# A change to a kernel

A Trainium2 kernel in raw Bass. Each change is traced through the code before it is run; then its result is given, and at the end why.

## The inputs

From the reference program:

~~~python
D_MODEL = 1024
BATCH = 1
SEQ = 1024
DEPTH = 2
GRID_W = 64
CTX_LEN = 256
EPS = 1e-6
F_GROUPS = 4
F_GDIM = 64
F_WIDTH = F_GROUPS * F_GDIM
NA_HEADS = 8
HEAD_DIM = 64
NA_WIDTH = NA_HEADS * HEAD_DIM
NA_WIN_R = 8
NA_WIN_C = 16
ATTN_SCALE = HEAD_DIM ** -0.5
ROPE_BASE = 10000.0
ROPE_HALF = HEAD_DIM // 2
ROPE_PER_AXIS = HEAD_DIM // 4
CONV_WIDTH = 256
CONV_K = 3
N_BRANCH = 3
COL_F = 0
COL_Q = COL_F + F_WIDTH
COL_K = COL_Q + NA_WIDTH
COL_V = COL_K + NA_WIDTH
COL_CX = COL_V + NA_WIDTH
COL_CB = COL_CX + CONV_WIDTH
COL_CC = COL_CB + CONV_WIDTH
COL_G = COL_CC + CONV_WIDTH
IN_WIDTH = COL_G + N_BRANCH * D_MODEL
N_EXPERTS = 16
N_GROUPS = 4
EXPERTS_PER_GROUP = N_EXPERTS // N_GROUPS
TOPK_GROUPS = 1
TOP_K = 2
D_EXPERT = 512
MOE_BLOCK = 128
kernel_name = 'hybrid_fourier_na_conv_grouped_moe_dit'
_drawn_inputs = setup_inputs
def setup_inputs(seed: int = 0) -> dict:
    key = jax.random.key(seed)
    ks = jax.random.split(key, 24)
    D = D_MODEL
    def nrm(k, shape, scale):
        return jax.random.normal(k, shape, jnp.float32) * scale
    return {
        'x': nrm(ks[0], (BATCH, SEQ, D), 1.0),
        'c': nrm(ks[1], (BATCH, D), 1.0),
        'ctx': nrm(ks[2], (BATCH, CTX_LEN, D), 1.0),
        'c_ctx': nrm(ks[3], (D,), 1.0),
        'ada_w': nrm(ks[4], (DEPTH, D, 6 * D), 0.5 * D ** -0.5),
        'ada_b': nrm(ks[5], (DEPTH, 6 * D), 0.02),
        'norm1_g': 1.0 + nrm(ks[6], (DEPTH, D), 0.05),
        'w_in': nrm(ks[7], (DEPTH, D, IN_WIDTH), D ** -0.5),
        'qn_g': 1.0 + nrm(ks[8], (DEPTH, HEAD_DIM), 0.05),
        'kn_g': 1.0 + nrm(ks[9], (DEPTH, HEAD_DIM), 0.05),
        'rpb': nrm(ks[10], (DEPTH, NA_HEADS, 2 * NA_WIN_R - 1, 2 * NA_WIN_C - 1), 0.2),
        'conv_w': nrm(ks[11], (DEPTH, CONV_K, CONV_WIDTH), CONV_K ** -0.5),
        'w_f': nrm(ks[12], (DEPTH, F_WIDTH, D), F_WIDTH ** -0.5),
        'w_na': nrm(ks[13], (DEPTH, NA_WIDTH, D), NA_WIDTH ** -0.5),
        'w_cv': nrm(ks[14], (DEPTH, CONV_WIDTH, D), CONV_WIDTH ** -0.5),
        'w_o': nrm(ks[15], (DEPTH, D, D), D ** -0.5),
        'norm2_g': 1.0 + nrm(ks[16], (DEPTH, D), 0.05),
        'router_w': nrm(ks[17], (D, N_EXPERTS), D ** -0.5),
        'router_b': nrm(ks[18], (N_EXPERTS,), 0.01),
        'w1': nrm(ks[19], (DEPTH, N_EXPERTS, D, D_EXPERT), D ** -0.5),
        'w3': nrm(ks[20], (DEPTH, N_EXPERTS, D, D_EXPERT), D ** -0.5),
        'w2': nrm(ks[21], (DEPTH, N_EXPERTS, D_EXPERT, D), D_EXPERT ** -0.5),
    }
def setup_inputs(seed=0):
    import zlib
    import numpy as np
    out = dict(_drawn_inputs(seed))
    spreads = {}
    factors = {'qn_g': 5.909, 'kn_g': 5.512, 'rpb': 6.499}
    for name, (base, spread) in spreads.items():
        noise = np.random.default_rng([zlib.crc32(name.encode()), seed]).standard_normal(out[name].shape)
        drawn = base * np.exp(spread * noise) if base else spread * noise
        out[name] = __import__('jax').numpy.asarray(drawn.astype(out[name].dtype))
    for name, factor in factors.items():
        out[name] = (out[name] * factor).astype(out[name].dtype)
    return out
~~~

## The kernel

This version passes the check below. Parts that the changes do not touch are left out, as marked.

~~~python
import concourse.bass as bass
from concourse import mybir
from contextlib import ExitStack
import numpy as np
F32 = mybir.dt.float32
F32R = mybir.dt.float32r
I32 = mybir.dt.int32
ALU = mybir.AluOpType
ACT = mybir.ActivationFunctionType
AX = mybir.AxisListType
P = 128
D = 1024
# ... lines 13 to 77 left out
def hybrid_backbone(nc, a, out):
    with ExitStack() as es:
# ... lines 80 to 113 left out
        names = {"stage": 0, "used": 0, "pool": 0}
        def sem(name):
            n = names["used"]
            names["used"] += 1
# ... lines 118 to 152 left out
        for n, (stage, args) in enumerate(stages):
            names.update(stage=n, used=0)
# ... lines 155 to 161 left out
PLAN_USED = 96
# ... lines 163 to 185 left out
def apart(eng, passed):
    eng.sem_inc(passed, 1)
# ... lines 188 to 249 left out
def arrive_and_project(s, layer, last):
# ... lines 251 to 325 left out
    with nc.Block() as block:
        @block.sync
        def _(sp):
# ... lines 329 to 351 left out
            else:
                used = sp.value_load(s["plan"][0:1, PLAN_USED:PLAN_USED + 1], min_val=1, max_val=48)
                sp.wait_ge(s["y_added"], used // 2 * 32 + 48)
                apart(sp, s_go)
# ... lines 356 to 770 left out
def conv_branch(s, layer, last):
# ... lines 772 to 795 left out
    s_x, s_g, s_u, s_y = sem("conv_x"), sem("conv_gate"), sem("conv_u"), sem("conv_y")
# ... lines 797 to 804 left out
    with nc.Block() as block:
# ... lines 806 to 821 left out
        def _(pe):
            turn = None
            for n, (j, (t0, tn, _)) in enumerate(work):
                if n == 0:
                    continue
                if n >= 2:
                    pe.wait_ge(s_g, n - 1)
# ... lines 829 to 851 left out
        def _(act):
            for k in range(KD):
                act.activation(whi[1][:, k], wb[:, 1, k], ACT.Copy).then_inc(s_whi, 1)
            for n, (j, (t0, tn, _)) in enumerate(work):
# ... lines 856 to 860 left out
                act.activation(YC[:, j, t0:t0 + tn], banks[3 * (n % 2) + 1][:, 0:tn], ACT.Copy).then_inc(s_g, 1)
            act.wait_ge(s_g, len(work))
        @block.vector
        def _(dve):
# ... lines 865 to 881 left out
            for n, (j, (t0, tn, off)) in enumerate(work):
# ... lines 883 to 899 left out
                for t0, tn, off in segs:
# ... lines 901 to 910 left out
                    dve.wait_ge(s_g, n + 1)
# ... lines 912 to 915 left out
def fourier_branch(s, layer, last):
# ... lines 917 to 933 left out
    with nc.Block() as block:
# ... lines 935 to 1033 left out
    to = attention_inputs(s)[2][(pair * 6 + k) % 3]
# ... lines 1035 to 1037 left out
def attention(s, layer, last):
# ... lines 1039 to 1095 left out
    with nc.Block() as block:
# ... lines 1097 to 1367 left out
def gates_and_merge(s, layer, last):
# ... lines 1369 to 1434 left out
    with nc.Block() as block:
# ... lines 1436 to 1638 left out
        def _(pool):
            def clear():
                if ada:
                    pool.wait_ge(s_rs, 32)
                pool.memset(zeros, 0.0).then_inc(s_zero, 1)
            def body(i, b, final, modulate):
                for n, (q, span) in enumerate(work):
                    if q == 0:
                        continue
                    t0, tn = spans[span]
                    c = b * 2 * NS + n - NS
                    pool.wait_ge(s_pr, i * U + (b * U + n + 4))
                    pool.wait_ge(s_mg, i * (2 * NS) + (c + 2))
                    to = MERGED[:, bass.ds(i + b, 1), t0:t0 + tn].rearrange("p o n -> p (o n)")
                    apart(pool, s_pool)
                    pool.tensor_tensor(to, to, prod[c % 2][:, 0:tn], ALU.add).then_inc(s_mg, 1)
            pool.sem_inc(s_mg, 2)
            chunks(pool, body, None, clear)
            pool.wait_ge(s_mg, 2 + KD * NS * 2)
def broadcast_columns(s, pe, columns, bank):
    for j, col in enumerate(columns):
        mm = pe.matmul(bank[:, j * P:(j + 1) * P], col.broadcast_to([P, P]), s["ident"][:], start=True, stop=True)
    return mm
def mix_and_route(s, layer, last):
    nc, sem, place, vec, mod, banks, part = (s[k] for k in ("nc", "sem", "place", "vec", "mod", "banks", "part"))
    NQ = NTX if last else NT
    NW = 1 if last else 2
    MERGED, MLO, MHI = merged_rows(s, last), part(A_R, KD, SEQ if last else TOK), part(A_H, NT, KD, P)
    at = A_R + KD * TOK
    wo = [place(A_ATT, KD, 512), place(at, KD, 512)]
    wlo = [part(A_ATT, KD, 512), part(at, KD, 512)]
    whi = [part(A_ATT + 4096, KD, 512), part(at + 4096, KD, 512)]
    g1 = place(A_ATT + 8192, 2, D)
    X, H2 = [place(i * D, D) for i in range(3)], [place((3 + i) * D, D) for i in range(3)]
    mul, add = place(6 * D, 2, D), place(8 * D, 2, D)
    HT2 = [place(A_H + t * D, KD, P) for t in range(NQ)]
    junk = [place(A_H + t * D, D) for t in range(NQ)]
    at = A_R + KD * TOK + 8192
    tmp = [place(at + i * 512, 512) for i in range(2)]
    at += D
    rw = place(at, KD, RW)
    rt = place(at + KD * RW, RT_TOTAL)
    ones = place(at + KD * RW + RT_TOTAL, P)
    at += KD * RW + RT_TOTAL + P
    tri, thr, iota = rt[:, RT_TRI:RT_TRI + P], rt[:, RT_THR:RT_THR + NT], rt[:, RT_IOTA:RT_IOTA + EXP]
    desc, start = rt[:, RT_DESC:RT_DESC + EXP], rt[:, RT_START:RT_START + EXP]
    upto, row = rt[:, RT_UPTO:RT_UPTO + EXP], rt[:, RT_ROW:RT_ROW + 1]
    fold = rt[:, RT_FOLD:RT_FOLD + EXP]
    free = [at]
    def cell(*dims):
        at, size = free[0], int(np.prod(dims))
        free[0] += (size + 7) // 8 * 8
        return place(at, *dims)
    S, M, OH = ([cell(*dims) for _ in range(2)] for dims in ((2, EXP), (2, EXP), (2, 2 * EXP)))
    MS = [cell(EXP) for _ in range(2)]
    SB, T1, T2 = cell(2, EXP), cell(2, EXP), cell(2, 2 * EXP)
    hi, both, top, mark = cell(8, 2), cell(8, 2), cell(8), cell(8)
    one, wd, fd = cell(2), cell(2, 2), cell(2, 2)
    sq, root, rstd, sqh = cell(NT), cell(NT), cell(NT), cell(4)
    nb, acc, nbr, cmp, cols, before = cell(8), cell(EXP), cell(EXP), cell(EXP), cell(8), cell(EXP)
    parts = [cell(P) for _ in range(2)]
    info, infof = s["info"], s["info"][:].bitcast(F32)
    dest, plan = s["dest"], s["plan"]
    s_w = [sem(f"w_o_loaded_{i}") for i in range(2)]
    s_xl, s_xst, s_hst = ([sem(f"{name}_{i}") for i in range(3)] for name in ("x_loaded", "x_stored", "h2_stored"))
    s_ld, s_init = sem("constants_loaded"), sem("slots_emptied")
    s_whi, s_wlo, s_mhi, s_mlo = sem("weights_hi"), sem("weights_lo"), sem("merged_hi"), sem("merged_lo")
    s_g1, s_rows, s_one = [sem(f"g1_rows_{w}") for w in range(2)], [sem(f"norm_rows_{w}") for w in range(2)], sem("ones")
    s_mm, s_t, s_x = sem("out_product"), sem("gated_out"), sem("x_updated")
    s_sq, s_rt, s_r, s_a, s_h2 = sem("squares2"), sem("root2"), sem("rstd2"), sem("rows_scaled2"), sem("h2_ready")
    s_half = sem("half_square")
    s_tn, s_tc, s_lg, s_sg = sem("h2_turned"), sem("h2_turned_copied"), sem("logits"), sem("router_scores")
    s_c, s_m, s_wt = sem("routing_step"), sem("chosen"), sem("weights_known")
    s_ms = sem("chosen_before")
    s_pt, s_ptc = sem("logit_parts"), sem("logit_parts_copied")
    s_pp, s_rk, s_dest = sem("ranks"), sem("ranks_read"), sem("slots_known")
    s_cnt, s_nb, s_up, s_cols, s_row = sem("counts"), sem("blocks"), sem("blocks_upto"), sem("plan_columns"), \
        sem("plan_rows")
    s_sent, s_zero, s_w1 = s["pool_dma_sem"]("tokens_sent"), sem("no_tokens_before"), sem("w1_loaded")
    w13 = place(A_W13, 2, 2 * KD, DE)
    w2 = place(A_W13 + 32768, 2, DE // P, D)[:, 0]
    s_w0, s_w2 = sem("w13_loaded"), sem("w2_loaded")
    def order(t, h):
# ... lines 1722 to 1728 stand in the diff
            def load_x(t):
                rows = s["x_rows"][t * P:(t + 1) * P]
                if layer == 0:
                    rows = s["a"]["x"][0][t * P:(t + 1) * P] if t < NTX else \
                        s["a"]["ctx"][0][(t - NTX) * P:(t - NTX + 1) * P]
                sp.dma_start(X[t % 3], rows).then_inc(s_xl[t % 3], 16)
            def load_rows(w):
                row = s["mod_rows"][layer, w:w + 1]
                sp.dma_start(g1[:, w], row[:, 0:D].broadcast_to([P, D])).then_inc(s_g1[w], 16)
                sp.dma_start(mul[:, w], s["gain_rows"][2 * layer + w:2 * layer + w + 1].broadcast_to([P, D]))\
                    .then_inc(s_rows[w], 16)
                sp.dma_start(add[:, w], row[:, D:2 * D].broadcast_to([P, D])).then_inc(s_rows[w], 16)
            load_x(0)
            for i in range(2):
                rows = slice(4 * i, 4 * i + 4)
                sp.dma_start(wo[1][:, rows], s["a"]["w_o"][layer, 1, :, rows]).then_inc(s_w[i], 16)
            load_rows(0)
            load_x(1)
            load_x(2)
            sp.dma_start(rw, s["a"]["router_w"]).then_inc(s_ld, 16)
            sp.dma_start(rt, s["a"]["routing"]).then_inc(s_ld, 16)
            sp.dma_start(info[:].rearrange("p t j c -> p (t j c)"), s["a"]["info_rows"]).then_inc(s_ld, 16)
            sp.dma_start(s["slot_info"], s["a"]["info_empty"]).then_inc(s_init, 16)
            for t in range(NQ):
                if t == NQ - 1:
                    if last:
                        sp.wait_ge(s_mm, 2 * NQ)
                        sp.dma_start(w13[:, 1], s["a"]["w13"][layer, 0]).then_inc(s_w0, 16)
                        sp.dma_start(w2, s["a"]["w2"][layer, 0]).then_inc(s_w2, 16)
                    else:
                        sp.wait_ge(s_lg, 8)
                        sp.dma_start(w13[:, 0, KD:], s["a"]["w13"][layer, 0, :, KD:]).then_inc(s_w0, 16)
                sp.wait_ge(s_x, updated(t))
                to = s["out"][0] if last else s["x_rows"]
                sp.dma_start(to[t * P:(t + 1) * P], X[t % 3]).then_inc(s_xst[t % 3], 16)
                sp.wait_ge(s_h2, t + 1 if t < NQ - 1 else NQ + 1)
                sp.dma_start(s["h2_rows"][t * P:(t + 1) * P], H2[t % 3]).then_inc(s_hst[t % 3], 16)
                if t + 3 < NQ:
                    sp.wait_ge(s_xst[t % 3], 16 * (t // 3 + 1))
                    load_x(t + 3)
                if t == 2 and not last:
                    load_rows(1)
                if t == 6:
                    sp.wait_ge(s_lg, 4)
                    sp.dma_start(w13[:, 0, 0:KD], s["a"]["w13"][layer, int(last), :, 0:KD]).then_inc(s_w1, 16)
            sp.wait_ge(s_w1, 16)
            sp.wait_ge(s_w0, 16)
            if not last:
                sp.dma_start(w2, s["a"]["w2"][layer, 0]).then_inc(s_w2, 16)
            sp.wait_ge(s_w2, 16)
            for q in range(3):
                sp.wait_ge(s_xst[q], 16 * len(range(q, NQ, 3)))
                sp.wait_ge(s_hst[q], 16 * len(range(q, NQ, 3)))
        @block.tensor
        def _(pe):
            def product(t, h, turned=None):
                n = order(t, h)
                if n >= 4:
                    pe.wait_ge(s_t, n - 3)
                if h == 0:
                    pe.wait_ge(s_mlo, t + 1)
                for k in range(KD):
                    if t == 0:
                        pe.wait_ge(s_wlo, h * KD + k + 1)
                    mm = split_product(pe, banks[n % 4][:], (MHI[:, t, k, :], MLO[:, k, t * P:(t + 1) * P]),
                                       (whi[h][:, k, :], wlo[h][:, k, :]), k == 0, k == KD - 1)
                    if turned is not None and k == KD // 2 - 1:
                        logit_parts(turned)
                mm.then_inc(s_mm, 1)
            def turn(t):
                pe.wait_ge(s_h2, t + 1)
                if t:
                    pe.wait_ge(s_tc, 2 * t)
                for h in range(2):
                    if t == NQ - 1 and h:
                        pe.wait_ge(s_h2, NQ + 1)
                    for j in range(4):
                        mm = pe.transpose(banks[4 + h][:, j * P:(j + 1) * P],
                                          H2[t % 3][:, (4 * h + j) * P:(4 * h + j + 1) * P], s["ident"][:])
                    mm.then_inc(s_tn, 1)
# ... lines 1809 to 1947 left out
        def _(dve):
# ... lines 1949 to 1956 left out
            def update(t, h):
# ... lines 1958 to 1963 left out
                if h == 0:
                    dve.wait_ge(s_xl[t % 3], 16 * (t // 3 + 1))
# ... lines 1966 to 2041 left out
                dve.wait_ge(s_wt, p + 1)
                dve.tensor_copy(dest[:, :, 2 * p:2 * p + 2], fd).then_inc(s_dest, 1)
            dve.memset(ones, 1.0).then_inc(s_one, 1)
            dve.memset(MS[1], 0.0).then_inc(s_zero, 1)
            dve.wait_ge(s_zero, 1)
            dve.sem_inc(s_wlo, WO_AHEAD)
            for k in range(WO_AHEAD, KD):
                leave_weights(0, k)
            for k in range(KD):
                leave_weights(1, k)
            update(0, 0)
            update(1, 0)
            dve.wait_ge(s_ld, 48)
            update(0, 1)
            norm(0)
            update(1, 1)
            for i in range(2, NQ + 3):
                if i < NQ:
                    update(i, 0)
                if i - 1 < NQ - 1:
                    norm(i - 1)
                if i % 2 and i >= 3:
                    mark_groups(i // 2 - 1)
                if i < NQ:
                    update(i, 1)
                if i % 2 and i >= 3:
                    choose(i // 2 - 1)
                if i == NQ - 1:
                    norm(i)
                if i % 2 and i >= 3:
                    weigh(i // 2 - 1)
                if i % 2 == 0 and i >= 4:
                    locate(i // 2 - 2)
            dve.wait_ge(s_cnt, 1)
            do(dve.tensor_copy(nb[0:EXP, 1:2], banks[6][0:EXP, 32:33]))
            do(dve.tensor_scalar(SB[0:EXP, 0, 0:NT], thr[0:EXP], nb[0:EXP, 1:2], None, ALU.is_lt))
            dve.tensor_reduce(nb[0:EXP, 0:1], SB[0:EXP, 0, 0:NT], AX.X, ALU.add).then_inc(s_nb, 1)
            dve.wait_ge(s_up, 1)
            do(dve.tensor_copy(acc, banks[4][:, 0:EXP]))
            do(dve.tensor_copy(nbr[:, 0:1], acc[:, 0:1]))
            do(dve.tensor_tensor(nbr[:, 1:EXP], acc[:, 1:EXP], acc[:, 0:EXP - 1], ALU.subtract))
            do(dve.tensor_scalar(nbr, nbr, -1.0, float(CAP // P), ALU.mult, ALU.add))
            do(dve.tensor_scalar(cmp, acc, row, None, ALU.is_le))
            do(dve.tensor_reduce(cols[:, 2:3], cmp, AX.X, ALU.add))
            do(dve.tensor_scalar(T1[:, 0], acc, acc[:, EXP - 1:EXP], None, ALU.is_lt))
            do(dve.tensor_reduce(cols[:, 3:4], T1[:, 0], AX.X, ALU.add))
            do(dve.tensor_tensor(T1[:, 0], cmp, nbr, ALU.mult))
            do(dve.tensor_reduce(cols[:, 4:5], T1[:, 0], AX.X, ALU.add))
            do(dve.tensor_tensor(cols[:, 0:1], cols[:, 2:3], cols[:, 3:4], ALU.min))
            dve.tensor_scalar(cols[:, 1:2], cols[:, 4:5], row, float(EXP * CAP // P), ALU.add, ALU.min)\
                .then_inc(s_cols, 1)
            do(dve.tensor_scalar(before, acc, acc[:, EXP - 1:EXP], 2.0, ALU.is_equal, ALU.mult))
            do(dve.tensor_tensor(before, before, acc, ALU.add))
            do(dve.memset(plan[:, PLAN_BEFORE:PLAN_BEFORE + 2], 0))
            do(dve.tensor_copy(plan[:, PLAN_BEFORE + 2:PLAN_BEFORE + EXP + 1], before[0:1, 0:EXP - 1]))
            do(dve.tensor_copy(plan[:, PLAN_USED:PLAN_USED + 1], acc[0:1, EXP - 1:EXP]))
            dve.wait_ge(s_row, 1)
            for j in range(2):
                do(dve.tensor_copy(plan[:, (PLAN_EXPERT, PLAN_START)[j]:(PLAN_EXPERT, PLAN_START)[j] + 48],
                                   banks[5][0:1, j * P:j * P + 48]))
        @block.gpsimd
        def _(pool):
            def leave_merged(t):
                pool.wait_ge(s_mhi, t + 1)
                at = slice(t * P, (t + 1) * P)
                pool.tensor_tensor(MLO[:, :, at], MERGED[:, :, at], MHI[:, t].bitcast(F32), ALU.subtract)\
                    .then_inc(s_mlo, 1)
            def send(t):
                pool.wait_ge(s_dest, t // 2 + 1)
                for j in range(2):
                    pool.indirect_dma_start(
                        out=s["slot_info"], out_offset=bass.IndirectOffsetOnAxis(dest[:, j, t:t + 1], 0),
                        in_=info[:, t, j], in_offset=None).then_inc(s_sent, 16)
            pool.sem_inc(s_mlo, 1)
            for t in range(1, 3):
                leave_merged(t)
            pool.wait_ge(s_init, 16)
            for i in range(2, NQ + 3):
                if i + 1 < NQ:
                    leave_merged(i + 1)
# ... lines 2122 to 2127 stand in the diff
    MAXB = ((SEQ if last else TOK) * 2 + EXP * (P - 1)) // P
    ROUNDS = MAXB // 2
    w13 = place(A_W13, 2, 2 * KD, DE)
    wlo, whi = part(A_W13, 2, 2 * KD, DE), part(A_W13 + 16384, 2, 2 * KD, DE)
    w2 = place(A_W13 + 32768, 2, DE // P, D)
    at = 0
    xb = [place(at + i * D, D) for i in range(2)]
    at += 2 * D
    xhi, xlo = [part(at + i * D, KD, P) for i in range(2)], [part(at + (2 + i) * D, KD, P) for i in range(2)]
    xraw = [place(at + (2 + i) * D, KD, P) for i in range(2)]
    at += 4 * D
    yb = [place(at + i * D, D) for i in range(2)]
    at += 2 * D
    sl, h3, gt = place(at, DE), place(at + DE, DE), place(at + 3 * DE, 4, P)
    gl = h3
    g2 = [place(at + 2 * DE, DE), place(A_W13 + 40960, DE)]
    plan = s["plan"]
    ident = s["ident"]
    PIECES = 4
    PK = 2 * KD // PIECES
    s_w13 = [[sem(f"w13_loaded_{b}_{i}") for i in range(PIECES)] for b in range(2)]
    s_w2 = [sem("w2_loaded_even"), sem("w2_loaded_odd")]
    s_whi, s_split = sem("w13_hi"), sem("w13_split")
    s_xb = [s["pool_dma_sem"](f"slots_loaded_{q}") for q in range(2)]
    s_add = s["y_added"] = s["pool_dma_sem"]("y_added")
    s_ahead, s_free = [sem(f"next_{name}_loaded") for name in ("x", "f", "v")], sem("even_slot_passed")
    s_tail, s_sc, s_b, s_bc = sem("blocks_passed"), sem("scale1_done"), sem("norm_rows"), sem("norm_rows_copied")
    next_rows = [(v, h) for v in (2, 0, 1) for h in range(2)]
    s_nhi, s_nlo, s_room = sem("next_hi"), sem("next_lo"), sem("even_w2_passed")
    s_ig, s_is = ([sem(f"{name}_{q}") for q in range(2)] for name in ("tokens_to_load", "tokens_to_add"))
    togather, toadd = s["togather"], s["toadd"]
    weight = [t[:].bitcast(F32)[:, 1:2] for t in toadd]
    s_tx, s_xh, s_xl, s_h1, s_h3, s_sl, s_g = sem("slots_turned"), sem("slots_hi"), sem("slots_lo"), \
        sem("w1_product"), sem("w3_product"), sem("silu"), sem("gated")
    s_tg, s_gc, s_3c, s_done = sem("gated_turned"), sem("gated_copied"), sem("w3_product_copied"), sem("stores_done")
    s_y, s_yc, s_sp = sem("w2_product"), sem("y_copied"), sem("loads_passed")
    s_pass, s_yz, s_xfirst = sem("gathers_passed"), sem("y_zeroed"), sem("first_slots_lo")
    if last:
        s_g2, s_g2c, s_yg = sem("g2_rows"), sem("g2_rows_copied"), sem("y_times_g2")
    def slot_of(e):
        return (e + last) % 2
    def loaded_ahead(e, i):
        return e == 0 or last and e == 1 and i < PIECES // 2
    def rounds(eng, body):
        used = eng.value_load(plan[0:1, PLAN_USED:PLAN_USED + 1], min_val=1, max_val=MAXB)
        with eng.Fori(0, ROUNDS) as r:
            with eng.If(used > r * 2 + 1):
                body(r)
# ... lines 2176 to 2182 stand in the diff
            for b in range(2):
                sp.sem_inc(s_w2[b], 16)
            def load_w2(e):
                sp.dma_start(w2[:, e % 2], s["a"]["w2"][layer, e]).then_inc(s_w2[e % 2], 16)
            for e in range(EXP):
                b = slot_of(e)
                if e >= 2:
                    before = sp.value_load(plan[0:1, PLAN_BEFORE + e:PLAN_BEFORE + e + 1], min_val=0, max_val=MAXB + 2)
                if e == 1:
                    for q in range(2):
                        sp.wait_ge(s_xb[q], 16)
                for i in range(PIECES):
                    if loaded_ahead(e, i):
                        sp.sem_inc(s_w13[b][i], 16)
                        continue
                    if e >= 2:
                        sp.wait_ge(s_split, e * PIECES + i + 1)
                        if i % (PIECES // 2) == 0:
                            sp.wait_ge((s_h1, s_h3)[2 * i // PIECES], before + 1)
                            apart(sp, s_sp)
                    sp.dma_start(w13[:, b, i * PK:(i + 1) * PK], s["a"]["w13"][layer, e, :, i * PK:(i + 1) * PK])\
                        .then_inc(s_w13[b][i], 16)
                if e == 1:
                    sp.sem_inc(s_w2[0], 16)
                if e >= 2:
                    sp.wait_ge(s_w2[e % 2], 16 * (e // 2 + 1))
                    sp.wait_ge(s_y, before * 2 + 2)
                    apart(sp, s_sp)
                if e >= 1:
                    load_w2(e)
            if not last:
                done = sp.value_load(plan[0:1, PLAN_BEFORE + EXP:PLAN_BEFORE + EXP + 1], min_val=0, max_val=MAXB + 2)
            if not last:
                for s_product in (s_h1, s_h3):
                    sp.wait_ge(s_product, done + 1)
                    apart(sp, s_free)
                sp.dma_start(place(A_H, NT, D)[:, 0:NTX], s["x_rows"][0:SEQ].rearrange("(t p) d -> p t d", p=P))\
                    .then_inc(s_ahead[0], 16)
                for i, (c, n) in enumerate(((0, F_WIDTH), (3, NAW))):
                    sp.dma_start(place(w_rows_at()[0][c], KD, n),
                                 s["a"]["w_rows"][layer + 1, :, KS[c] * KD:KS[c] * KD + n * KD]
                                 .rearrange("p (k n) -> p k n", k=KD)).then_inc(s_ahead[1 + i], 16)
                sp.wait_ge(s_y, done * 2 + 2)
                sp.sem_inc(s_room, 1)
                sp.wait_ge(s_ahead[0], 16)
            for b in range(2):
                for i in range(PIECES):
                    sp.wait_ge(s_w13[b][i], 16 * (EXP // 2))
                sp.wait_ge(s_w2[b], 16 * (EXP // 2 + 1))
        @block.tensor
        def _(pe):
            pe.sem_inc(s_h1, 1)
            pe.sem_inc(s_h3, 1)
            pe.sem_inc(s_y, 2)
            def turn_slots(half, b, n):
                if half == 0:
                    pe.wait_ge(s_xb[b], n // 2 * 16 + 16)
                pe.wait_ge(s_xh, n * 4 + (2 * half + 2))
                for j in range(4):
                    mm = pe.transpose(banks[half][:, j * P:(j + 1) * P],
                                      xb[b][:, (4 * half + j) * P:(4 * half + j + 1) * P], ident[:])
                mm.then_inc(s_tx, 1)
            def up(a, b, e, slot):
                for k in range(KD):
                    if k % PK == 0:
                        pe.wait_ge(s_split, e * PIECES + ((a * KD + k) // PK + 2 * PIECES + 1))
                    mm = split_product(pe, banks[2 + a][:], (xhi[b][:, k, :], xlo[b][:, k, :]),
                                       [w[:, bass.ds(slot, 1), a * KD + k, :].rearrange("p o n -> p (o n)")
                                        for w in (whi, wlo)], k == 0, k == KD - 1)
                mm.then_inc((s_h1, s_h3)[a], 1)
            if last:
                for h in range(2):
                    cols = [s["mod"][:, layer, 5 * KD + 4 * h + j, 0:1] for j in range(4)]
                    broadcast_columns(s, pe, cols, banks[6 + h]).then_inc(s_g2, 1)
                pe.wait_ge(s_g2c, 2)
            keep_turning(s, pe, banks[4], 17 if last else 28)
            for n in range(2):
                turn_slots(0, n, n)
                turn_slots(1, n, n)
            first = pe.value_load(plan[0:1, PLAN_EXPERT:PLAN_EXPERT + 1], min_val=0, max_val=EXP - 1)
            slot = pe.snap(slot_of(first), min_val=0, max_val=1)
# ... lines 2264 to 2268 left out
            def turn_gated(r, b):
                pe.wait_ge(s_g, r * 2 + (b + 2))
# ... lines 2271 to 2274 left out
            def down(r, b, e):
                slot = pe.snap(e % 2, min_val=0, max_val=1)
                evens, odds = pe.snap(e // 2 * 16 + 32), pe.snap((e + 1) // 2 * 16 + 16)
# ... lines 2278 to 2287 left out
            def body(r):
                experts_of = [pe.value_load(plan[0:1, bass.ds(r * 2 + (b + PLAN_EXPERT), 1)], min_val=0, max_val=EXP - 1)
                              for b in range(3)]
                slots = [pe.snap(slot_of(e), min_val=0, max_val=1) for e in experts_of]
                for b in range(2):
                    pe.wait_ge(s_xl, r * 4 + (2 * b + 4))
# ... lines 2294 to 2301 left out
            used = rounds(pe, body)
            R = pe.snap(used // 2)
            e = pe.value_load(plan[0:1, bass.ds(R * 2 + PLAN_EXPERT, 1)], min_val=0, max_val=EXP - 1)
            turn_gated(R, 0)
            down(R, 0, e)
            pe.wait_ge(s_h1, R * 2 + 2)
            pe.wait_ge(s_h3, R * 2 + 2)
            pe.wait_ge(s_y, R * 4 + 4)
# ... lines 2310 to 2312 left out
            if not last:
                pe.wait_ge(s_yc, R * 4 + 4)
                apart(pe, s_tail)
# ... lines 2316 to 2322 left out
        def _(act):
# ... lines 2324 to 2344 left out
            def silu(n):
                act.wait_ge(s_h1, n + 2)
                act.wait_ge(s_g, n + 1)
                act.activation(sl, banks[2][:], ACT.Silu).then_inc(s_sl, 1)
            def copy_h3(n):
                act.wait_ge(s_h3, n + 2)
                act.wait_ge(s_g, n + 1)
# ... lines 2352 to 2359 left out
            def load_to_add(r, b):
                act.wait_ge(s_add, r * 32 + (16 * b + 16))
                apart(act, s_done)
# ... lines 2363 to 2372 left out
            def body(r):
                for b in range(2):
                    act.wait_ge(s_xb[b], r * 16 + 32)
                    apart(act, s_done)
# ... lines 2377 to 2384 left out
            used = rounds(act, body)
            R = act.snap(used // 2)
            if not last:
                copy_gated(R, 0)
            load_to_add(R, 0)
            copy_y(R, 0)
# ... lines 2391 to 2395 left out
            for b in range(2):
                act.wait_ge(s_ig[b], R * 16 + 32)
                act.wait_ge(s_xb[b], R * 16 + 32)
            apart(act, s_done)
        @block.vector
        def _(dve):
# ... lines 2402 to 2425 left out
            if last:
                used = dve.value_load(plan[0:1, PLAN_USED:PLAN_USED + 1], min_val=1, max_val=MAXB)
                dve.wait_ge(s_tg, used // 2 * 2 + 2)
                apart(dve, s_tail)
                dve.tensor_copy(gt.rearrange("p a b -> p (a b)"), banks[4][:]).then_inc(s_gc, 1)
            if not last:
                raw_at, hi_at = w_rows_at()
                pieces = [(0, F_WIDTH, slice(0, KD))] + [(3, NAW, slice(k, k + 4)) for k in (0, 4)]
                for i, (c, n, ks) in enumerate(pieces):
                    raw, hi, lo = place(raw_at[c], KD, n), part(hi_at[c], KD, n), part(raw_at[c], KD, n)
                    dve.wait_ge(s_ahead[min(i, 1) + 1], 16)
                    if i == 1:
                        dve.wait_ge(s_room, 1)
                    dve.tensor_copy(hi[:, ks], raw[:, ks]).then_inc(s_nhi, 1)
                    dve.wait_ge(s_nhi, i + 1)
                    dve.tensor_tensor(lo[:, ks], raw[:, ks], hi[:, ks].bitcast(F32), ALU.subtract).then_inc(s_nlo, 1)
                dve.wait_ge(s_nlo, len(pieces))
                gains = vec[:, V_N1 + (layer + 1) * KD:V_N1 + (layer + 2) * KD]
                dve.tensor_scalar(s["scale1"][:], s["mod"][:, layer + 1, KD:2 * KD, :], 1.0, None, ALU.add)\
                    .then_inc(s_sc, 1)
                dve.wait_ge(s_sc, 1)
                dve.tensor_tensor(s["scale1"][:], s["scale1"][:], gains.unsqueeze(2).broadcast_to([P, KD, 2]),
                                  ALU.mult).then_inc(s_sc, 1)
        @block.gpsimd
        def _(pool):
            pool.sem_inc(s_g, 1)
            pool.sem_inc(s_xl, 2)
            def leave_turned(half, b, n):
                pool.wait_ge(s_xh, n * 4 + (2 * half + 6))
                at = slice(4 * half, 4 * half + 4)
                pool.tensor_tensor(xlo[b][:, at], xraw[b][:, at], xhi[b][:, at].bitcast(F32), ALU.subtract)\
                    .then_inc(s_xl, 1)
            def gate(n):
                pool.wait_ge(s_sl, n + 2)
                pool.wait_ge(s_3c, n + 2)
                pool.tensor_tensor(gl, h3, sl, ALU.mult).then_inc(s_g, 1)
            def gather_rows(b):
                pool.indirect_dma_start(out=xb[b], out_offset=None, in_=s["h2_rows"],
                                        in_offset=bass.IndirectOffsetOnAxis(togather[b][:, 0:1], 0))\
                    .then_inc(s_xb[b], 16)
            def gather(b, n):
                pool.wait_ge(s_ig[b], n // 2 * 16 + 16)
                gather_rows(b)
            def add_rows(b):
                pool.indirect_dma_start(out=s["out"][0] if last else s["acc"],
                                        out_offset=bass.IndirectOffsetOnAxis(toadd[b][:, 0:1], 0),
                                        in_=yb[b], in_offset=None, compute_op=ALU.add).then_inc(s_add, 16)
            for n in range(2):
                gather(n, n)
            for b in range(2):
                pool.memset(yb[b], 0.0).then_inc(s_yz, 1)
            for n in range(2):
                if n:
                    leave_turned(0, n, n)
                    leave_turned(1, n, n)
                pool.wait_ge(s_tx, 2 * n + 2)
                gather(n, n + 2)
                pool.wait_ge(s_yz, n + 1)
                pool.wait_ge(s_is[n], 16)
                if n:
                    gate(0)
                    pool.wait_ge(s_add, 16)
                add_rows(n)
            def add_block(r, b):
                if last:
                    pool.wait_ge(s_g2c, 2)
                    for h in range(2):
                        pool.wait_ge(s_yc, r * 4 + (2 * b + h + 3))
                        apart(pool, s_pass)
                        y = yb[b][:, h * 512:(h + 1) * 512]
                        pool.tensor_tensor(y, y, g2[h], ALU.mult).then_inc(s_yg, 1)
                    pool.wait_ge(s_yg, r * 4 + (2 * b + 2))
                else:
                    pool.wait_ge(s_yc, r * 4 + (2 * b + 4))
                pool.wait_ge(s_add, r * 32 + (16 * b + 32))
                apart(pool, s_pass)
                add_rows(b)
            def body(r):
                for b in range(2):
                    leave_turned(0, b, r * 2 + (b + 2))
                    gate(r * 2 + (b + 1))
                    leave_turned(1, b, r * 2 + (b + 2))
                    pool.wait_ge(s_tx, r * 4 + (2 * b + 6))
                    pool.wait_ge(s_ig[b], r * 16 + 48)
                    apart(pool, s_pass)
# ... lines 2511 to 2517 stand in the diff
    with nc.Block() as block:
        @block.sync
        def _(sp):
            s["clear_last"](sp)
            used = sp.value_load(s["plan"][0:1, PLAN_USED:PLAN_USED + 1], min_val=1, max_val=48)
            sp.wait_ge(s["y_added"], used // 2 * 32 + 48)
            apart(sp, s_go)
def _constants():
    c = np.zeros((P, C_TOTAL), np.float32)
    c[:, C_ID:C_ID + P] = np.eye(P)
    angle = 2 * np.pi * (np.outer(np.arange(64), np.arange(64)) % 64) / 64
    for i, length in enumerate((SEQ, CTX)):
        for j, m in enumerate((np.cos(angle), -np.sin(angle))):
            m = m / np.sqrt(length * 64)
            at = C_DFT + (2 * i + j) * P
            c[0:64, at:at + 64] = m
            c[64:128, at + 64:at + 128] = m
    angle = 2 * np.pi * (np.outer(np.arange(CTX), np.arange(CTX)) % CTX) / CTX
    d = np.stack([np.cos(angle), np.sin(angle)]).reshape(2, 2, P, CTX).transpose(2, 1, 0, 3)
    c[:, C_DCTX:C_DCTX + 4 * CTX] = d.reshape(P, 4 * CTX)
    c[:, C_SEL:C_SEL + 2] = np.arange(P)[:, None] % 32 == np.arange(2)
    c[:, C_ALT:C_ALT + 2] = 1 - 2 * (np.arange(P)[:, None] % 2)
    for v in range(2):
        for w in range(2):
            c[[w, 32 + w, 64 + w, 96 + w, 2] + [3] * (1 - v), C_PICK + (2 * v + w) * P:C_PICK + (2 * v + w + 1) * P] = 1
    t = np.arange(SEQ)
    inv = np.power(np.float32(10000.0), -np.arange(HD // 4, dtype=np.float32) / np.float32(HD // 4))
    ang = np.concatenate([(t // GRID_W).astype(np.float32)[:, None] * inv,
                          (t % GRID_W).astype(np.float32)[:, None] * inv], 1).astype(np.float32)
    cos, sin = np.cos(ang), np.sin(ang)
    trig = np.stack([np.concatenate([cos, cos], 1), np.concatenate([-sin, sin], 1)])
    trig = trig.reshape(2, NTX, P, HD).transpose(2, 0, 1, 3).astype(np.float32)
    dft = []
    for first, step, tiles in ((0, 4, FOLD2), (2, 4, FOLD2), (1, 2, FOLD)):
        angle = 2 * np.pi * (np.outer(np.arange(tiles * P), np.arange(first, SEQ // 2, step)) % SEQ) / SEQ
        part = np.stack([np.cos(angle), np.sin(angle)])
        dft.append(part.reshape(2, tiles, P, -1).transpose(0, 2, 1, 3).reshape(2, P, -1))
    dft = np.concatenate(dft, 2)
    return c, trig, dft.astype(np.float32)
def _routing():
    r = np.zeros((P, RT_TOTAL), np.float32)
    r[:, RT_TRI:RT_TRI + P] = np.triu(np.ones((P, P)), 1)
    r[:, RT_THR:RT_THR + NT] = P * np.arange(NT)
    r[:, RT_IOTA:RT_IOTA + EXP] = np.arange(EXP)
    r[:, RT_DESC:RT_DESC + EXP] = 32 - np.arange(EXP)
    r[:, RT_START:RT_START + EXP] = CAP * np.arange(EXP)
    r[0:EXP, RT_UPTO:RT_UPTO + EXP] = np.triu(np.ones((EXP, EXP)))
    r[:, RT_ROW] = np.arange(P)
    r[:, RT_FOLD:RT_FOLD + EXP] = np.arange(P)[:, None] % RW == np.arange(EXP)
    rows = np.zeros((P, NT, 2, 2), np.int32)
    rows[..., 0] = (np.arange(P)[:, None] + P * np.arange(NT))[:, :, None]
    empty = np.zeros((SLOTS, 2), np.int32)
    empty[:, 0] = TOK + np.arange(SLOTS) % P
    return r, rows.reshape(P, NT * 4), empty
def _bias_places():
    places = np.zeros((6, P, LOCAL), np.int64)
    for rb in range(2):
        for case, cb in enumerate((0, 1, 3)):
            r, c = (x.reshape(-1, 1) for x in np.meshgrid(np.arange(BLOCK_R) + rb * BLOCK_R,
                                                          np.arange(BLOCK_C) + cb * BLOCK_C, indexing="ij"))
            kr, kc = (x.reshape(1, -1) for x in np.meshgrid(np.arange(KEY_R) + rb * 4,
                                                            np.arange(KEY_C) + KEY_C0[cb], indexing="ij"))
            r0 = np.clip(r - WIN_R // 2, 0, ROWS - WIN_R)
            c0 = np.clip(c - WIN_C // 2, 0, GRID_W - WIN_C)
            inside = (kr >= r0) & (kr < r0 + WIN_R) & (kc >= c0) & (kc < c0 + WIN_C)
            at = (kr - r + WIN_R - 1) * RPB_C + kc - c + WIN_C - 1
            places[rb * 3 + case] = np.where(inside, at, RPB_R * RPB_C)
    return places
def kernel(**inputs):
    import concourse.bacc as bacc
    from concourse.bass_utils import run_bass_kernel_spmd as run
    def arr(name):
        return np.asarray(inputs[name])
    def columns(v):
        return v.reshape(-1, P).T
    vectors = np.zeros((P, V_TOTAL), np.float32)
    vectors[:, V_C:V_C + 2 * KD:2] = columns(arr("c")[0])
    vectors[:, V_C + 1:V_C + 2 * KD:2] = columns(arr("c_ctx"))
    for layer in range(DEPTH):
        vectors[:, V_ADAB + layer * 48:V_ADAB + (layer + 1) * 48] = columns(arr("ada_b")[layer])
# ... lines 2598 to 2641 left out
~~~

## The check

Each version is built for the chip and then run in the instruction-level simulator with its race detector on. The run must end, and the outputs must be finite and agree with the reference within bounds. A version can fail by a data race, a semaphore race, a deadlock, NaN or inf, wrong values, a read of memory that it has not written, or a refusal by the build. The simulator fills memory that was never written with NaN and refuses most reads of bytes that still belong to an earlier tile.

## Change 1, to the kernel above

~~~diff
--- before.py
+++ after.py
@@ -1722,7 +1722,7 @@
         return 2 * h + t if t < 2 else 2 * t + h
     def updated(t):
         return order(t, 1) + 1
-    with nc.Block() as block:
+    with nc.Block(no_gpsimd_drain=True) as block:
         @block.sync
         def _(sp):
             s["clear_last"](sp)
@@ -2122,6 +2122,7 @@
                 if i % 2 == 0 and i >= 4:
                     send(i - 4)
                     send(i - 3)
+            pool.wait_ge(s_mlo, NQ)
             pool.wait_ge(s_sent, 32 * NQ)
 def experts(s, layer, last):
     nc, sem, place, banks, part, vec = (s[k] for k in ("nc", "sem", "place", "banks", "part", "vec"))
@@ -2176,7 +2177,7 @@
         return used
     def block_start(eng, n):
         return eng.value_load(plan[0:1, bass.ds(n + PLAN_START, 1)], min_val=0, max_val=EXP * CAP // P) * P
-    with nc.Block() as block:
+    with nc.Block(no_gpsimd_drain=True) as block:
         @block.sync
         def _(sp):
             s["clear_last"](sp)
@@ -2511,7 +2512,11 @@
                     gather_rows(b)
                     add_block(r, b)
             used = rounds(pool, body)
-            add_block(pool.snap(used // 2), 0)
+            R = pool.snap(used // 2)
+            add_block(R, 0)
+            pool.wait_ge(s_xl, R * 4 + 4)
+            pool.wait_ge(s_g, R * 2 + 2)
+            apart(pool, s_pass)
 def finish_adds(s, layer, last):
     nc = s["nc"]
     s_go = s["sem"]("adds_passed")
~~~

### Trace

1. Hunks in order.
 - 1722: the block of `mix_and_route` opens with `no_gpsimd_drain=True`.
 - 2122: Pool gains `pool.wait_ge(s_mlo, NQ)` ahead of its wait on `s_sent`.
 - 2177: the block of `experts` opens with the same flag.
 - 2511: `used // 2` is snapped once as `R`; after `add_block(R, 0)` come waits `s_xl >= R*4+4` and `s_g >= R*2+2`, then `apart(pool, s_pass)`. No buffer, bank or shape moves.

2. Can `s_mlo` reach NQ? `pool.sem_inc(s_mlo, 1)` gives 1; `range(1, 3)` gives t=1,2, so 3. The loop calls `leave_merged(i + 1)` while `i + 1 < NQ`. For NQ=8: i=2 gives t=3, i=4 gives t=5, i=6 gives t=7, and i=7 gives none. That is 5 more, total 8. For NQ=10 it is 3+7=10. The wait equals the final total, so it is met exactly by all increments. Each `leave_merged` depends on `s_mhi`, and the added wait stands after every Pool instruction, so nothing upstream depends on it: no cycle.

3. What else does Pool leave open in `mix_and_route`? Its work is `leave_merged` and `send`. For NQ=8, even i=4,6,8,10 send t=0..7, two DMAs of 16 each: 32*8=256, which `pool.wait_ge(s_sent, 32 * NQ)` demands in full. The Trainium skill's page on DMA says only the full increment means landing, so reads of `dest` and `info` and writes to `slot_info` are closed. MLO writes close through `s_mlo`, attached to the tensor op itself.

4. Trip count in `experts`. `rounds` runs the body when `used > r*2+1`: used=1 gives 0 trips, used=2 gives 1, used=3 gives 1, used=20 gives 10. That is `used // 2` = R.

5. `s_xl`: the initial increment gives 2; the prologue with n=1 gives two calls of `leave_turned`, so 4; each body trip gives 4. Final 4R+4, the waited value. With R=0 it is 4; with R=10 it is 44. `s_g`: 1 initially, `gate(0)` makes 2, two per trip: 2R+2, again the total. Neither new wait can be short or hang. Neither semaphore is incremented by another printed writer; ACT and PE only wait on `s_g`, and PE waits on `s_xl`.

6. Remaining Pool work in `experts`, whose completion the removed drain may have covered.
 - `memset(yb[b])` posts `s_yz`; the prologue waits 1, then 2.
 - `tensor_tensor(y, y, g2[h])` posts `s_yg`: 4R+2 at the end, and `add_block(R, 0)` waits r*4+2 = 4R+2.
 - Gathers post `s_xb[b]`: 16+16+16R, and ACT waits `R * 16 + 32` on both b before its end.
 - Adds post 32 in the prologue, 32 per trip, 16 last: 32R+48. Pool waits 32R+32, leaving only the last add open.

7. Is that last add dangerous now? It reads `yb[0]` and `toadd[0]` after Pool leaves. Its count is `s["y_added"]`, a `pool_dma_sem` handed on: `finish_adds` and `arrive_and_project` both wait `used // 2 * 32 + 48`, the exact total. The added waits do not cover it, but those readers do. Whether other engines of the next block hold off the bytes through `s_go` is left out; `toadd` itself has no printed writer there.

8. Semaphore clearing: the next stage calls `s["clear_last"](sp)`. A Pool completion still pending could collide with the clear. Steps 2, 3, 5 and 6 show `s_mlo`, `s_sent`, `s_xl`, `s_g`, `s_yz`, `s_yg` and `s_xb` all waited to their totals by some engine before its end. `s_pass` gains one unwaited increment, but `sem_inc` is a sequencer instruction issued by Pool itself in program order before whatever closes the block, unlike an engine completion. The body of `clear_last` is left out.

9. Register form: `R` is snapped as PE and ACT already snap it, and `R * 4 + 4` matches PE's `pe.wait_ge(s_y, R * 4 + 4)`. Two register waits in succession also occur in PE's tail (`s_h1`, `s_h3`), and `apart` follows here. `add_block(R, 0)` evaluates the same expressions as before.

10. Weighing: every Pool engine instruction of both blocks is closed by an exact-total wait, and the one open DMA has its cross-stage wait. The riskiest access is the last scatter-add outliving the block, closed by `sp.wait_ge(s["y_added"], used // 2 * 32 + 48)`; the unwaited `s_pass` increment is the remaining doubt. The forecast is a pass.

Verdict before the run: it passes the check (chance of passing: 83 in 100).

### Result

The version passed the check. It also gave the right result on a Trainium2 chip.

## Why change 1 passed

A near version failed with a semaphore race:

~~~text
SemaphoreRace: SP (I-12996) clears semaphore 129:slots_lo_6 from 60 to 0 but is not ordered after these increments of it, which may then land after it:
  Pool (I-12937) (incremented it to 60)
~~~

From that version to this one:

~~~diff
--- before.py
+++ after.py
@@ -2513,5 +2513,9 @@
                     add_block(r, b)
             used = rounds(pool, body)
-            add_block(pool.snap(used // 2), 0)
+            R = pool.snap(used // 2)
+            add_block(R, 0)
+            pool.wait_ge(s_xl, R * 4 + 4)
+            pool.wait_ge(s_g, R * 2 + 2)
+            apart(pool, s_pass)
 def finish_adds(s, layer, last):
     nc = s["nc"]
~~~

The place most likely to break is the end of Pool's stream in `experts`. With `no_gpsimd_drain=True` the block no longer drains Pool at its end, so each Pool completion needs a wait that orders it before SP's clear of the semaphore.

`leave_turned` increments `s_xl` on completion of a Pool `tensor_tensor`. The count is 2 at the start, 4 after the prologue, then 4 per trip: 4R+4. The printed PE wait inside `rounds` is `r * 4 + (2 * b + 4)`, at most 4R+2 in the last trip (r=R-1, b=1), so no printed wait on `s_xl` reached the final total. `pool.wait_ge(s_xl, R * 4 + 4)` meets the exact total.

The near version lacks only the tail lines. Its message says SP clears `slots_lo_6` "from 60 to 0" without order after Pool's increment to 60; 60 = 4*14+4, so R=14. The semaphore is `s_xl`, named `slots_lo`. The message names the pair.

`s_g` has the matching wait at 2R+2, which PE's `turn_gated(R, 0)` also reaches (`r * 2 + (b + 2)`). In the passing kernel before the change, the default block end, with its Pool drain, most likely gave the order. The rule comes from the message: a clear must be ordered after every earlier increment of that semaphore.

The trace in hindsight. Steps 5 and 8 decided it: the exact-total wait on `s_xl` before SP's clear. The message reports nothing for `s_g`, so the run does not show that its new wait was needed. Step 5 treats the waits mainly as a count and hang question; step 8 names the collision with the clear, which is the fault the near version shows. Step 5's totals recount correctly: 4R+4, 2R+2, and 4 or 44 at R=0 or 10. Step 6's totals also hold: `s_yg` 4R+2, `s_xb` 16R+32, `s_add` 32R+48.

Steps 7 and 8 leaned on left-out lines (next block's use of `s_go`, the body of `clear_last`). The pass settles, for the simulator's checks and that chip run, the doubts about the last scatter-add and the unwaited `s_pass` increment.

To carry over. When a block's Pool drain is removed, list each semaphore that Pool's engine instructions increment and check that some wait reaches its final total before the semaphore is cleared.
